# A change to a kernel

A Trainium2 kernel in raw Bass. Each change is traced through the code before it is run; then its result is given, and at the end why.

## The inputs

From the reference program:

~~~python
D_MODEL = 1024
BATCH = 1
SEQ = 256
DEPTH = 1
MEM_LEN = 256
ATT_HEADS = 8
ATT_HEAD_DIM = 64
ATT_WIDTH = ATT_HEADS * ATT_HEAD_DIM
MOBA_BLOCK = 256
MOBA_TOPK = 3
QUERY_CHUNK = 32
REL_BUCKETS = 32
REL_MAX_DIST = 128
CONV_WIDTH = D_MODEL // 2
CONV_K = 3
XATT_HEADS = 4
XATT_HEAD_DIM = 128
XATT_WIDTH = XATT_HEADS * XATT_HEAD_DIM
N_BRANCH = 3
N_EXPERTS = 32
TOP_K = 4
D_EXPERT = D_MODEL
SWIGLU_LIMIT = 7.0
SWIGLU_ALPHA = 1.702
ROUTE_BLOCK = 128
EPS = 1e-5
NEG = -1e30
IN_COLS = 3 * ATT_WIDTH + 3 * CONV_WIDTH + XATT_WIDTH + N_BRANCH * D_MODEL
kernel_name = "hybrid_moba_shortconv_xattn_moe"
_drawn_inputs = setup_inputs
def setup_inputs(seed: int = 0) -> dict:
    key = jax.random.key(seed)
    ks = jax.random.split(key, 24)
    f32 = jnp.float32
    L = DEPTH
    def nrm(k, shape, fan_in):
        return jax.random.normal(k, shape, f32) * (fan_in ** -0.5)
    def gain(k, shape):
        return 1.0 + 0.05 * jax.random.normal(k, shape, f32)
    return {
        "x": jax.random.normal(ks[0], (BATCH, SEQ, D_MODEL), f32),
        "mem": jax.random.normal(ks[1], (BATCH, MEM_LEN, D_MODEL), f32),
        "rel_bias": 0.3 * jax.random.normal(ks[2], (REL_BUCKETS, ATT_HEADS), f32),
        "norm_mix_g": gain(ks[3], (L, D_MODEL)),
        "w_in": nrm(ks[4], (L, D_MODEL, IN_COLS), D_MODEL),
        "b_gate": 0.1 * jax.random.normal(ks[5], (L, N_BRANCH, D_MODEL), f32),
        "conv_w": nrm(ks[6], (L, CONV_K, CONV_WIDTH), CONV_K),
        "norm_mem_g": gain(ks[7], (L, D_MODEL)),
        "w_mem_kv": nrm(ks[8], (L, D_MODEL, 2 * XATT_WIDTH), D_MODEL),
        "w_br_att": nrm(ks[9], (L, ATT_WIDTH, D_MODEL), ATT_WIDTH),
        "w_br_conv": nrm(ks[10], (L, CONV_WIDTH, D_MODEL), CONV_WIDTH),
        "w_br_xatt": nrm(ks[11], (L, XATT_WIDTH, D_MODEL), XATT_WIDTH),
        "w_out": nrm(ks[12], (L, D_MODEL, D_MODEL), D_MODEL),
        "norm_ffn_g": gain(ks[13], (L, D_MODEL)),
        "w_router": nrm(ks[14], (L, D_MODEL, N_EXPERTS), D_MODEL),
        "b_router": 0.01 * jax.random.normal(ks[15], (L, N_EXPERTS), f32),
        "w_gu": nrm(ks[16], (L, N_EXPERTS, D_MODEL, 2 * D_EXPERT), D_MODEL),
        "b_gu": 0.01 * jax.random.normal(ks[17], (L, N_EXPERTS, 2 * D_EXPERT), f32),
        "w_down": nrm(ks[18], (L, N_EXPERTS, D_EXPERT, D_MODEL), D_EXPERT),
        "b_down": 0.01 * jax.random.normal(ks[19], (L, N_EXPERTS, D_MODEL), f32),
        "norm_final_g": gain(ks[20], (D_MODEL,)),
    }
def setup_inputs(seed=0):
    import zlib
    import numpy as np
    out = dict(_drawn_inputs(seed))
    spreads = {}
    factors = {'norm_mem_g': 3.748, 'b_router': 3.136, 'b_gu': 8.0, 'b_down': 8.0}
    for name, (base, spread) in spreads.items():
        noise = np.random.default_rng([zlib.crc32(name.encode()), seed]).standard_normal(out[name].shape)
        drawn = base * np.exp(spread * noise) if base else spread * noise
        out[name] = __import__('jax').numpy.asarray(drawn.astype(out[name].dtype))
    for name, factor in factors.items():
        out[name] = (out[name] * factor).astype(out[name].dtype)
    return out
~~~

## The kernel

This version passes the check below. Parts that the changes do not touch are left out, as marked.

~~~python
import concourse.bass as bass
from concourse import mybir
import numpy as np
import math
from contextlib import ExitStack
P = 128
D = 1024
S = 256
M = 256
ATT_H, ATT_D = 8, 64
X_H, X_D = 4, 128
CONV = 512
E = 32
# ... lines 14 to 20 left out
F = D
KC = D // P
TT = S // P
# ... lines 24 to 27 left out
RING = 16
PIECE = 2048
# ... lines 30 to 35 left out
GROUPS = [(b, w, half) for b, w in BRANCHES for half in range(2)]
N_PROJ = len(PROJ)
FIRST_HEAD = N_PROJ - ATT_H
N_MIX = N_PROJ + 3 * len(GROUPS) + 4
# ... lines 40 to 49 left out
C_ID, C_TRI, C_SLOT, C_HALF, C_PICK = 0, P, 2 * P, 3 * P, 4 * P
C_KEPT = C_PICK + STEPS + 1
# ... lines 52 to 76 left out
def build(nc, a, out, scratch, ctx):
# ... lines 78 to 83 left out
    AX = mybir.AxisListType
    def sb(name, shape, dt=fp32):
        return nc.alloc_sbuf_tensor(name, shape, dt)
    at_of = {}
    def region(name, shape):
        tensor = sb(name, shape)
        at_of[name] = nc.sbuf_base - 4 * math.prod(shape[1:])
        return tensor
    def rounded(name, shape, where, at):
        return nc.alloc_sbuf_tensor_at(name, shape, fp32r, offset=at_of[where] + 4 * at)
    ring = region("ring", [P, RING, PIECE])
    dring = region("dring", [P, DRING, PIECE])
    region_x = region("region_x", [P, 2048])
    region_h = region("region_h", [P, 2048])
# ... lines 98 to 107 stand in the diff
    norm = sb("norm", [P, 4, 8])
    more_i32 = sb("more_i32", [1, 1], i32)
    best_u = sb("best_u", [P, TT, 8], u32)
    ident = consts[:, C_ID:C_ID + P]
    before = consts[:, C_TRI:C_TRI + P]
    slot_no = consts[:, C_SLOT:C_SLOT + P]
    half_of = consts[:, C_HALF:C_HALF + P]
    pick = consts[:, C_PICK:C_KEPT]
    g_mix, g_mem, g_ffn = cols[:, 0:8], cols[:, 8:16], cols[:, 16:24]
    b_gate = cols[:, 24:48]
    conv_w = cols[:, 48:60]
    top, negtop, sums = stats[:, 0], stats[:, 1], stats[:, 2]
    w_high = [rounded(f"w_high{n}", [P, PIECE], "ring", (13 + n) * PIECE) for n in range(3)]
    w_low = [rounded(f"w_low{n}", [P, PIECE], "ring", n * PIECE) for n in range(MIX_RING)]
    hT = dring[:, 0, :].rearrange("p (c t) -> p c t", c=KC)
    hT_low = rounded("hT_low", [P, KC, S], "dring", 0)
    hT_high = rounded("hT_high", [P, KC, S], "dring", PIECE)
    memT = dring[:, 2, :].rearrange("p (c t) -> p c t", c=KC)
    memT_low = rounded("memT_low", [P, KC, M], "dring", 2 * PIECE)
    memT_high = rounded("memT_high", [P, KC, M], "dring", 3 * PIECE)
    qk = dring[:, 2, :].rearrange("p (c t) -> p c t", c=8)
    y_att_high = rounded("y_att_high", [P, 4, S], "dring", 2 * PIECE)
    y_att_low = rounded("y_att_low", [P, 4, S], "dring", 2 * PIECE + 1024)
    merged = dring[:, 3, :].rearrange("p (c t) -> p c t", c=KC)
    merged_low = rounded("merged_low", [P, KC, S], "dring", 3 * PIECE)
    merged_high = rounded("merged_high", [P, KC, S], "region_r", 0)
# ... lines 134 to 136 left out
    y_x_high = rounded("y_x_high", [P, X_H, S], "region_x", 0)
    y_x_low = rounded("y_x_low", [P, X_H, S], "region_x", 1024)
    x2 = mem_nat
# ... lines 140 to 142 left out
    x_again = x_nat
    h2 = x_nat
    squares = ring[:, 13, :].rearrange("p (t d) -> p t d", t=TT)
# ... lines 146 to 148 left out
    y_conv_low = rounded("y_conv_low", [P, 4, S], "region_r", 3072)
    y_conv_high = rounded("y_conv_high", [P, 4, S], "ring", 12 * PIECE)
    z = region_r[:, 4096:4096 + 4 * (S + 2)].rearrange("p (c t) -> p c t", c=4)
    vx = ring[:, 12, 1024:2048].rearrange("p (t c) -> p t c", t=TT)
    flip = region_r[:, 3072:3072 + P]
    sig = [region_r[:, 5128 + 512 * n:5640 + 512 * n] for n in range(2)]
    rows = region_r[0:60, 5128:5256]
# ... lines 156 to 179 stand in the diff
    gain_out = ring[:, 8, 0:D]
    rank = region_r[:, 5508:5572].rearrange("p (t e) -> p t e", t=TT)
    small = region_r[:, 5572:5588]
    w_rt = region_r[:, 5588:5844].rearrange("p (c e) -> p c e", c=KC)
    b_rt = region_r[:, 5844:5876]
    wexpT = region_r[0:E, 5876:6132]
    bank = [nc.alloc_psum_tensor(f"bank{n}", [P, 512], fp32) for n in range(8)]
    acc = [bank[0:2], bank[2:4]]
    gate_ps, lin_ps, tr_ps, y_ps = bank[4], bank[5], bank[6], bank[7]
    def sem(name):
        return ctx.enter_context(nc.semaphore(name))
# ... lines 191 to 197 stand in the diff
    pieces_used, downs_used = sem("pieces_used"), sem("downs_used")
# ... lines 199 to 206 stand in the diff
    conv_high, conv_parts, y_att_high_ready = sem("conv_high"), sem("conv_parts"), sem("y_att_high_ready")
    merged_high_ready, merged_parts = sem("merged_high_ready"), sem("merged_parts")
# ... lines 209 to 221 stand in the diff
    block = ctx.enter_context(nc.Block())
    @block.sync
    def _(sp):
        def mixer_piece(p, src, chunks):
            if p >= MIX_RING:
                sp.wait_ge(pieces_used, p - MIX_RING + 1)
            q = mixer_slot(p)
            sp.dma_start(ring[:, q, :].rearrange("p (c n) -> p c n", c=chunks), src).then_inc(piece_in[q], 16)
        sp.dma_start(table_hot, a["table_hot"]).then_inc(table_in, 16)
        for t in range(TT):
            sp.dma_start(mem_nat[:, t, :], a["mem"][0, t * P:(t + 1) * P, :]).then_inc(mem_in[t], 16)
        sp.dma_start(rows, a["rows"]).then_inc(rows_in, 16)
        sp.dma_start(consts[:, :], a["consts"][:, 0:C_KEPT]).then_inc(rows_in, 16)
        for t in range(TT):
            sp.dma_start(x_nat[:, t, :], a["x"][0, t * P:(t + 1) * P, :]).then_inc(x_in[t], 16)
        sp.dma_start(flip, a["consts"][:, C_KEPT:]).then_inc(flip_in, 16)
        p = 0
        for name, col in PROJ:
            if p == 3:
                sp.wait_ge(bias_in, 16)
            mixer_piece(p, a[name][0, :, col:col + 256].rearrange("(c p) n -> p c n", p=P), KC)
            p += 1
        for b, name, half in GROUPS:
# ... lines 245 to 253 left out
        sp.wait_ge(y_att_sb, ATT_H // 2 + X_H)
        sp.dma_start(x_again, a["x"][0].rearrange("(t p) d -> p t d", p=P)).then_inc(x_again_in, 16)
        def expert_up(expert, slot0, uses, chunks=range(KC)):
            for c in chunks:
                if uses is not None:
                    sp.wait_ge(pieces_used, uses + c)
# ... lines 260 to 262 left out
        def expert_down(expert, uses):
            for j in range(DRING):
                if uses is not None:
                    sp.wait_ge(downs_used, uses + j)
                sp.dma_start(dring[:, j, :].rearrange("p (c n) -> p c n", c=2),
                             a["w_down"][0, bass.ds(expert, 1), j * 256:(j + 1) * 256, :]
                             .rearrange("e (c p) n -> p (e c) n", p=P)).then_inc(down_in[j], 16)
        expert_up(0, 8, N_MIX - MIX_RING + 1, range(MIX_RING - 8))
        expert_up(1, 0, N_MIX - 7)
        expert_up(0, 8, None, range(MIX_RING - 8, KC))
        expert_down(0, None)
        sp.wait_ge(passes_ready, 1)
        more = sp.value_load(more_i32[0:1, 0:1], min_val=0, max_val=PASSES - 1)
        with sp.Fori(0, more * (E // 2) + (E // 2 - 1 - IN_ORDER)) as i:
            expert_up((i * 2 + 2) % E, 8, i * 16 + (N_MIX - RING + 17))
            expert_down((i * 2 + 1) % E, i * 8 + 1)
            expert_up((i * 2 + 3) % E, 0, i * 16 + (N_MIX - RING + 25))
            expert_down((i * 2 + 2) % E, i * 8 + 5)
        ups, downs = more * (KC * E) + (N_MIX - RING + 1), more * (DRING * E) + (1 - DRING)
        e0 = E - 2 * IN_ORDER
        expert_down(e0 - 1, downs + DRING * (e0 - 1))
        with sp.Fori(0, IN_ORDER) as i:
            for u in range(2):
                e = i * 2 + (e0 + u)
# ... lines 287 to 292 stand in the diff
            sp.dma_start(out[0, t * P:(t + 1) * P, :], x2[:, t, :]).then_inc(out_done, 16)
        sp.wait_ge(out_done, 16 * TT)
    @block.gpsimd
    def _(pool):
        pool.wait_ge(dist_sb, 1)
# ... lines 298 to 313 stand in the diff
        act.activation(norm[:, 0, 4:6], norm[:, 0, 2:4], ACT.Sqrt)
        def square_sums(src, into, n, t):
            act.activation(into[:, t, :], src[:, t, :], ACT.Square, accum_out=norm[:, n, t:t + 1]).then_inc(sq_done, 1)
        def root(n):
            act.wait_ge(mean_done, n + 2)
            act.activation(norm[:, n, 4:6], norm[:, n, 2:4], ACT.Sqrt).then_inc(root_done, 1)
        def w_high_part(p):
            if p >= N_MIX:
# ... lines 322 to 324 left out
            if p >= 3:
                act.wait_ge(pieces_used, p - 2)
            act.activation(w_high[p % 3][:, :], ring[:, q, :], ACT.Copy).then_inc(w_high_ready, 1)
        def act_high_part(u, src, dst):
            act.wait_ge(gained, u + 1)
            t, half = u % 4 // 2, u % 2
            cut = (slice(None), slice(4 * half, 4 * half + 4), slice(t * P, (t + 1) * P))
            act.activation(dst[cut], src[cut], ACT.Copy).then_inc(act_high, 1)
# ... lines 333 to 336 left out
        act.wait_ge(sq_done, TT)
# ... lines 338 to 342 left out
        act.wait_ge(sq_done, 2 * TT)
# ... lines 344 to 347 left out
        def exp(hh):
# ... lines 349 to 354 left out
            else:
                act.wait_ge(probsT_done, hh - 1)
                for n in range(TT):
                    cut = slice(n * 256, n * 256 + 256)
# ... lines 359 to 362 left out
        def probsT_copy(hh):
            act.wait_ge(probsT_done, hh + 1)
            n = 384 if hh < ATT_H else 512
            act.activation(probsT[hh % 2][:, 0:n], bank[4][:, 0:n], ACT.Copy).then_inc(probsT_sb, 1)
        def pv_high(hh):
# ... lines 368 to 372 left out
            act.activation(dst, bank[5][:, 0:256], ACT.Copy).then_inc(y_att_high_ready, 1)
# ... lines 374 to 380 left out
        for p in range(N_PROJ):
# ... lines 382 to 385 left out
            if PROJ[p][0] == "w_in" and CB <= PROJ[p][1] < CC:
                k = (PROJ[p][1] - CB) // P
                act.wait_ge(proj_sb, p + 1)
                act.activation(y_conv_high[:, k:k + 2, :], y_conv[:, k:k + 2, :], ACT.Copy).then_inc(conv_high, 1)
            heads(p - FIRST_HEAD)
        def sigmoid(n):
            b, _, half = GROUPS[n // 2]
            act.wait_ge(pieces_used, N_PROJ + 3 * (n // 2) + n % 2 + 1)
            if n >= 2:
                act.wait_ge(merged_sb, n - 1)
            for k in range(2):
                tile = b * 8 + half * 4 + (n % 2) * 2 + k
# ... lines 398 to 400 left out
        def merged_high_part(n):
# ... lines 402 to 404 left out
            act.wait_ge(merged_sb, n + 1)
            act.activation(merged_high[:, tile:tile + 2, :], merged[:, tile:tile + 2, :], ACT.Copy)\
                .then_inc(merged_high_ready, 1)
        for g in range(len(GROUPS)):
# ... lines 409 to 412 left out
            sigmoid(2 * g + 1)
            w_high_part(p + 4)
            heads(ATT_H + 2 * g + 1)
            merged_high_part(2 * g)
# ... lines 417 to 424 stand in the diff
        for t in range(TT):
            last = act.activation(elog[:, t, :], logit[:, t, :], ACT.Exp, bias=small[:, t:t + 1])
        last.then_inc(router_exp, 1)
        act.wait_ge(passes_ready, 1)
        more = act.value_load(more_i32[0:1, 0:1], min_val=0, max_val=PASSES - 1)
        with act.Fori(0, more * (E // 2) + E // 2) as i:
            for u in range(2):
                s = i * 2 + u
                act.wait_ge(g_ready, s + 1)
                act.activation(sg, g_sb, ACT.Sigmoid, scale=ALPHA).then_inc(sig_ready, 1)
                act.wait_ge(scaT_done, s + 1)
                act.wait_ge(y_ready, s + 1)
                act.activation(unused, y_ps[:, 0:TT * P], ACT.Copy, accum_out=w_slot).then_inc(w_slot_ready, 1)
                act.wait_ge(hidT_done, s + 1)
                act.activation(hidT, tr_ps[:, :], ACT.Copy).then_inc(hidT_sb, 1)
                act.wait_ge(downs_used, (s + 1) * DRING)
                act.wait_ge(w_slot_ready, s + 1)
# ... lines 442 to 447 stand in the diff
            act.wait_ge(mean_done, 5 + t)
            act.activation(norm[:, 3, 4 + t:5 + t], norm[:, 3, 2 + t:3 + t], ACT.Sqrt).then_inc(root_done, 1)
    @block.vector
    def _(dve):
        steps = [0]
        def link(ins):
            steps[0] += 1
# ... lines 455 to 461 stand in the diff
            dve.tensor_scalar(norm[:, n, 2:4], norm[:, n, 0:2], 1.0 / D, EPS, ALU.mult, ALU.add).then_inc(mean_done, 1)
            dve.wait_ge(root_done, n + 1)
            link(dve.reciprocal(norm[:, n, 6:8], norm[:, n, 4:6]))
        def normalise(n, src, dst, done):
            for t in range(TT):
                dve.tensor_scalar(dst[:, t, :], src[:, t, :], norm[:, n, 6 + t:7 + t], None, ALU.mult).then_inc(done, 1)
        def with_gain(ps, gain, dst, half, t, done):
            g4 = gain[:, 4 * half:4 * half + 4].unsqueeze(2).broadcast_to([P, 4, P])
            dve.tensor_tensor(dst[:, 4 * half:4 * half + 4, t * P:(t + 1) * P],
                              ps[:, :].rearrange("p (c t) -> p c t", c=4), g4, ALU.mult).then_inc(done, 1)
# ... lines 472 to 475 left out
        def act_low_parts(u0, src, high, low):
            for u in range(u0, u0 + 4):
                dve.wait_ge(act_high, u + 1)
                t, half = u % 4 // 2, u % 2
                cut = (slice(None), slice(4 * half, 4 * half + 4), slice(t * P, (t + 1) * P))
                dve.tensor_tensor(low[cut], src[cut], high[cut].bitcast(fp32), ALU.subtract).then_inc(hT_parts, 1)
        def w_low_part(p):
            if p >= N_MIX:
# ... lines 484 to 500 left out
        def projection(u):
            dve.wait_ge(pieces_used, u + 1)
# ... lines 503 to 514 left out
            elif col >= CU:
                k = (col - CU) // P
                dve.wait_ge(proj_sb, u - 1)
                ins = dve.tensor_tensor(z[:, k:k + 2, 2:], ps, z[:, k:k + 2, 2:], ALU.mult)
# ... lines 519 to 521 left out
            else:
                k = (col - CB) // P
                ins = dve.tensor_tensor(y_conv[:, k:k + 2, :], ps, y_conv[:, k:k + 2, :], ALU.mult)
# ... lines 525 to 533 left out
        def head_top(hh):
            dve.wait_ge(scores_done, hh + 1)
            ps, pr = bank[2 + hh % 2], probs[hh % 2]
            if hh < ATT_H:
# ... lines 538 to 542 left out
                dve.scalar_tensor_tensor(pr[:, 256:384], ps[:, 256:384], ATT_D ** -0.5, bias[:, hh, 128:256],
                                         ALU.mult, ALU.add).then_inc(att_scores_read, 1)
# ... lines 545 to 551 left out
            dve.tensor_scalar(negtop[:, hh, :], top[:, hh, :], -scale, None, ALU.mult).then_inc(top_ready, 1)
        def head_norm(hh):
# ... lines 554 to 559 left out
            last.then_inc(probs_ready, 1)
# ... lines 561 to 573 left out
        for p in range(N_PROJ):
# ... lines 575 to 587 left out
            if PROJ[p - 1][0] == "w_in" and CB <= PROJ[p - 1][1] < CC:
                k = (PROJ[p - 1][1] - CB) // P
                dve.wait_ge(conv_high, k // 2 + 1)
                dve.tensor_tensor(y_conv_low[:, k:k + 2, :], y_conv[:, k:k + 2, :],
                                  y_conv_high[:, k:k + 2, :].bitcast(fp32), ALU.subtract).then_inc(conv_parts, 1)
            if p >= FIRST_HEAD:
                head_top(p - FIRST_HEAD)
        def combine(n):
# ... lines 596 to 599 left out
            if n % 2:
                dve.wait_ge(pieces_used, N_PROJ + 3 * g + 3)
            else:
                dve.wait_ge(branch_done, g + 1)
            if g < 2:
                dve.tensor_tensor(dst, bank[6 + n % 2][:, :], sig[n % 2], ALU.mult).then_inc(merged_sb, 1)
            else:
                link(dve.tensor_tensor(sig[n % 2], bank[6 + n % 2][:, :], sig[n % 2], ALU.mult))
                dve.wait_ge(merged_sb, n)
                dve.tensor_tensor(dst, dst, sig[n % 2], ALU.add).then_inc(merged_sb, 1)
        def merged_low_part(n):
# ... lines 611 to 614 left out
            dve.tensor_tensor(merged_low[:, tile:tile + 2, :], merged[:, tile:tile + 2, :],
                              merged_high[:, tile:tile + 2, :].bitcast(fp32), ALU.subtract).then_inc(merged_parts, 1)
        for g in range(len(GROUPS)):
# ... lines 618 to 625 left out
                if u == 0:
                    w_low_part(p + 4)
                    combine(2 * g)
            merged_low_part(2 * g)
            combine(2 * g + 1)
# ... lines 631 to 653 stand in the diff
        dve.max_index(best_u[:, 0, :], best[:, 0, :], logit[:, 0, :])
        link(dve.max_index(best_u[:, 1, :], best[:, 1, :], logit[:, 1, :]))
        link(dve.tensor_copy(best_i, best_u[:, :, :]))
        for k in range(TOPK):
            for t in range(TT):
                if k == 0:
                    last = dve.tensor_scalar(mask[:, t, :], slot_no[:, 0:E], best_i[:, t, 0:1], None, ALU.is_equal)
                else:
                    last = dve.scalar_tensor_tensor(mask[:, t, :], slot_no[:, 0:E], best_i[:, t, k:k + 1],
                                                    mask[:, t, :], ALU.is_equal, ALU.add)
# ... lines 664 to 672 stand in the diff
            for b in range(PASSES):
                last = dve.tensor_scalar(wexp[:, t, b * E:(b + 1) * E], elog[:, t, :], small[:, 4 + t:5 + t], None, ALU.mult)
        dve.memset(wexp[:, :, STEPS:], 0.0)
# ... lines 676 to 693 stand in the diff
            last.then_inc(gat_ready, 1)
        def scatter_matrix(s):
            for t in range(TT):
                last = dve.tensor_scalar(sca[:, t, :], slot_no, place[:, t, bass.ds(s, 1)], wexp[:, t, bass.ds(s, 1)],
                                         ALU.is_equal, ALU.mult)
            last.then_inc(sca_ready, 1)
        def bias_selector(s):
# ... lines 701 to 719 stand in the diff
        more = dve.value_load(more_i32[0:1, 0:1], min_val=0, max_val=PASSES - 1)
        with dve.Fori(0, more * (E // 2) + E // 2) as i:
            for u in range(2):
                s = i * 2 + u
                dve.wait_ge(gathered, s + 1)
                gather_matrix(s + 1)
                dve.wait_ge(pieces_used, (s + 1) * KC + N_MIX)
                dve.tensor_scalar(g_sb, gate_ps[:, :], LIMIT, None, ALU.min).then_inc(g_ready, 1)
                dve.tensor_scalar(hid, lin_ps[:, :], LIMIT, -LIMIT, ALU.min, ALU.max).then_inc(up_read, 1)
                dve.wait_ge(g_ready, s + 1)
                dve.wait_ge(up_read, s + 2)
                dve.scalar_tensor_tensor(hid, hid, 1.0, g_sb, ALU.add, ALU.mult).then_inc(hid_half, 1)
                dve.wait_ge(hid_half, s + 1)
                dve.wait_ge(sig_ready, s + 1)
                dve.tensor_tensor(hid, hid, sg, ALU.mult).then_inc(hid_ready, 1)
                dve.wait_ge(w_slot_ready, s + 1)
                dve.wait_ge(scattered, s + 1)
                dve.tensor_scalar(scaT[:, :, :].rearrange("p t s -> p (t s)"), y_ps[:, 0:TT * P], 0.0, None, ALU.not_equal)\
                    .then_inc(scaT_sb, 1)
                bias_selector(s + 1)
                dve.wait_ge(gathered, s + 2)
                dve.tensor_tensor(xg, tr_ps[:, :].rearrange("p (c s) -> p c s", c=KC),
                                  g_ffn.unsqueeze(2).broadcast_to([P, KC, SLOTS]), ALU.mult).then_inc(xg_sb, 1)
# ... lines 743 to 747 left out
                dve.scalar_tensor_tensor(y_parts[0:64, 512:1024], y_ps[64:128, :], w_slot[64:128, :],
                                         y_parts[64:128, 512:1024].bitcast(fp32), ALU.mult, ALU.subtract)\
                    .then_inc(y_ready, 1)
        dve.wait_ge(acc_done, 1)
        dve.wait_ge(final_gain_in, 16)
        for t in range(TT):
            for half in range(2):
                cut = slice(half * 512, half * 512 + 512)
                last = dve.tensor_tensor(x2[:, t, cut], acc[t][half][:, :], x2[:, t, cut], ALU.add)
            last.then_inc(sum_ready, 1)
        for t in range(TT):
            dve.wait_ge(sq_done, 3 * TT + t + 1)
            dve.tensor_scalar(norm[:, 3, 2 + t:3 + t], norm[:, 3, t:t + 1], 1.0 / D, EPS, ALU.mult, ALU.add)\
                .then_inc(mean_done, 1)
            dve.wait_ge(root_done, 4 + t)
# ... lines 763 to 766 left out
    def _(pe):
        mm, transpose = pe.matmul, pe.transpose
# ... lines 769 to 775 left out
        def transposed(src, u, out_bank, done):
            t, half = u // 2, u % 2
            for c in range(4):
                last = transpose(out_bank[:, c * P:(c + 1) * P], src[:, t, (4 * half + c) * P:(4 * half + c + 1) * P], ident)
            last.then_inc(done, 1)
        pe.wait_ge(table_in, 16)
        mm(bank[3][0:ATT_H, 0:TOEP], table, hot, start=True, stop=True).then_inc(dist_done, 1)
        pe.wait_ge(rows_in, 16 * 2)
        transpose(bank[2][:, 0:60], rows, ident[0:60, 0:60]).then_inc(cols_done, 1)
# ... lines 785 to 787 left out
        def projection(u):
# ... lines 789 to 794 left out
            for k in range(2):
                dst, cut = bank[u % 2][:, k * 256:k * 256 + 256], slice(k * P, k * P + P)
# ... lines 797 to 800 left out
            last.then_inc(pieces_used, 1)
        def scores(hh):
            dst = bank[2 + hh % 2]
            if hh < ATT_H:
# ... lines 805 to 811 left out
                mm(dst[:, 256:384], q[:, 0:P], k[:, 0:P], start=True, stop=True).then_inc(scores_done, 1)
# ... lines 813 to 821 left out
        def probs_transposed(hh):
            pe.wait_ge(probs_ready, hh + 1)
# ... lines 824 to 876 left out
        def gate_logits(n):
# ... lines 878 to 887 left out
            last.then_inc(pieces_used, 1)
        def branch(g, second):
# ... lines 890 to 892 left out
            if b == 1:
                pe.wait_ge(conv_parts, 2)
            else:
                pe.wait_ge(y_att_sb, ATT_H // 2 + (X_H if b == 2 else 0))
            if g:
                pe.wait_ge(merged_sb, 2 * g - 1 + second)
            for k in range(2):
                at = (2 * second + k) * P
                for c in range(4):
                    last = product(bank[6 + second][:, k * 256:k * 256 + 256], w, y,
                                   (slice(None), c, slice(at, at + P)), (slice(None), c, slice(0, S)), c == 0, c == 3)
            last.then_inc(pieces_used if second else branch_done, 1)
# ... lines 905 to 914 left out
        for j in range(4):
            pe.wait_ge(merged_parts, 2 if j < 2 else 4)
            w = parts(N_MIX - 4 + j, 2)
            for k in range(2):
                c = 2 * j + k
                for t in range(TT):
                    for half in range(2):
                        last = product(bank[2 + 2 * t + half][:, :], (merged_high, merged_low), w,
# ... lines 923 to 958 stand in the diff
                for t in range(TT):
# ... lines 960 to 973 stand in the diff
                s = i * 2 + u
                slot0 = 8 if u == 0 else 0
                pe.wait_ge(sel_ready, s + 1)
                pe.wait_ge(up_read, s + 1)
                for k, ps in enumerate((gate_ps, lin_ps)):
                    mm(ps[:, :], sel[:, :], b_parts[:, k * 512:k * 512 + 512], start=True, stop=False)
                pe.wait_ge(xg_sb, s + 1)
                for c in range(KC):
                    pe.wait_ge(piece_in[slot0 + c], i * 16 + 16 * (loads_before(slot0 + c) + 1))
                    for k, ps in enumerate((gate_ps, lin_ps)):
                        for half in range(2):
                            last = mm(ps[64 * half:64 * half + 64, :], xg[:, c, :],
                                      ring[:, slot0 + c, k * F + half * 512:k * F + half * 512 + 512],
                                      start=False, stop=(c == KC - 1))
# ... lines 988 to 994 stand in the diff
                last.then_inc(scaT_done, 1)
                pe.wait_ge(hidT_sb, s + 1)
                gather(s + 1)
                pe.wait_ge(hid_ready, s + 1)
                pe.wait_ge(xg_sb, s + 2)
                for c in range(4):
                    last = transpose(tr_ps[:, c * P:(c + 1) * P], hid[:, c * P:(c + 1) * P], ident)
                last.then_inc(hidT_done, 1)
                pe.wait_ge(hidT_sb, s + 2)
                pe.wait_ge(scaT_sb, s + 2)
                pe.wait_ge(w_slot_ready, s + 1)
                for c in range(KC):
                    if c % 2 == 0:
                        pe.wait_ge(down_in[c // 2], (s + 1) * 16)
                    lhsT = hidT[:, (c % 4) * P + 64 * (c // 4):(c % 4) * P + 64 * (c // 4) + 64]
                    for half in range(2):
                        at = (c % 2) * D + half * 512
                        last = mm(y_ps[64 * half:64 * half + 64, :], lhsT, dring[:, c // 2, at:at + 512],
# ... lines 1013 to 1021 stand in the diff
def kernel(**inputs):
    import numpy as _np
    import concourse.bacc as _bacc
    from concourse import mybir as _mybir
    from concourse.bass_utils import run_bass_kernel_spmd as _run
    nc = _bacc.Bacc("TRN2", target_bir_lowering=False, num_devices=1)
    given = {name: _np.ascontiguousarray(inputs[name]) for name in _INS}
    given["consts"], hot = shape_constants()
    given["rows"] = _np.concatenate([given.pop(k).reshape(-1, P) for k in
# ... lines 1031 to 1036 stand in the diff
        args[name] = nc.dram_tensor(f"in_{name}_dram", value.shape, _mybir.dt.from_np(value.dtype), kind="ExternalInput").ap()
    out = nc.dram_tensor("out_0_dram", (1, S, D), _mybir.dt.float32, kind="ExternalOutput").ap()
    scratch = nc.dram_tensor("bias_scratch", [ATT_H, 384], _mybir.dt.float32, kind="Internal").ap()
    trunk_layer(nc, args, out, scratch)
    r = _run(nc, [arrays], core_ids=[0])
    return r.results[0]["out_0_dram"]
~~~

## The check

Each version is built for the chip and then run in the instruction-level simulator with its race detector on. The run must end, and the outputs must be finite and agree with the reference within bounds. A version can fail by a data race, a semaphore race, a deadlock, NaN or inf, wrong values, a read of memory that it has not written, or a refusal by the build. The simulator fills memory that was never written with NaN and refuses most reads of bytes that still belong to an earlier tile.

## Change 1, to the kernel above

~~~diff
--- before.py
+++ after.py
@@ -98,10 +98,12 @@
     region_r = region("region_r", [P, 6152])
     scaT = rounded("scaT", [P, TT, P], "region_r", 5000)
     sel = rounded("sel", [P, P], "region_r", 5256)
-    b_parts = rounded("b_parts", [P, 1024], "region_r", 0)
+    b_parts = rounded("b_parts", [P, 1024], "region_r", 2048)
     y_parts = sb("y_parts", [P, 1024], fp32r)
     consts = sb("consts", [P, C_KEPT])
-    ones = sb("ones", [P, P])
+    counting = sb("counting", [P, 2, P], mybir.dt.bfloat16)
+    mask = nc.alloc_sbuf_tensor_at("mask", [P, TT, E], mybir.dt.bfloat16,
+                                   offset=at_of["region_r"] + 4 * 5384)
     cols = sb("cols", [P, 60])
     zero = sb("zero", [P, 2])
     stats = sb("stats", [P, 3, HEADS, 2])
@@ -156,24 +158,23 @@
     table_hot = region_r[0:BUCKETS + 1, 5256:5264 + TOEP]
     table, hot = table_hot[:, 0:ATT_H], table_hot[:, ATT_H:]
     bias_of_dist = region_r[0:ATT_H, 5650:5650 + TOEP]
-    squares2 = region_r[:, 2048:4096].rearrange("p (t d) -> p t d", t=TT)
-    b_gu = region_r[:, 0:1024]
-    b_down = region_r[0:E, 1024:2048]
-    hidT = region_r[:, 1024:1536]
-    xg = region_r[:, 2048:2560].rearrange("p (c s) -> p c s", c=KC)
-    g_sb = region_r[:, 2560:3072]
-    sg = region_r[:, 3072:3584]
-    hid = region_r[:, 3584:4096]
-    h2T = region_r[:, 2048:4096].rearrange("p (c t) -> p c t", c=KC)
+    squares2 = region_r[:, 3072:4096].unsqueeze(1).broadcast_to([P, TT, D])
+    b_gu = region_r[:, 4096:5120]
+    b_down = ring[0:E, 9, 0:D]
+    xg = region_r[:, 0:512].rearrange("p (c s) -> p c s", c=KC)
+    g_sb = region_r[:, 512:1024]
+    sg = region_r[:, 1024:1536]
+    hid = region_r[:, 1536:2048]
+    hidT = region_r[:, 3072:3584]
+    x2T = region_r[:, 0:2048].rearrange("p (c t) -> p c t", c=KC)
+    logit_parts = region_r[:, 4096:4352]
     place = region_r[:, 4096:4096 + 2 * (STEPS + 1)].rearrange("p (t s) -> p t s", t=TT)
     wexp = region_r[:, 4354:4354 + 2 * (STEPS + 1)].rearrange("p (t s) -> p t s", t=TT)
     gat = region_r[:, 4612:4612 + TT * SLOTS].rearrange("p (t s) -> p t s", t=TT)
     sca = region_r[:, 4740:4740 + TT * P].rearrange("p (t s) -> p t s", t=TT)
     w_slot = region_r[:, 6132:6133]
-    unused = region_r[:, 1536:1536 + TT * P]
+    unused = region_r[:, 3584:3584 + TT * P]
     logit = region_r[:, 5316:5380].rearrange("p (t e) -> p t e", t=TT)
-    mask = region_r[:, 5380:5444].rearrange("p (t e) -> p t e", t=TT)
-    hit = region_r[:, 5444:5476]
     best = region_r[:, 5476:5492].rearrange("p (t k) -> p t k", t=TT)
     best_i = region_r[:, 5492:5508].rearrange("p (t k) -> p t k", t=TT)
     elog = region_r[:, 4612:4676].rearrange("p (t e) -> p t e", t=TT)
@@ -191,7 +192,7 @@
     x_in = [sem(f"x_in{t}") for t in range(TT)]
     mem_in = [sem(f"mem_in{t}") for t in range(TT)]
     table_in, flip_in, rows_in, bias_in, scratch_out = sem("table_in"), sem("flip_in"), sem("rows_in"), sem("bias_in"), sem("scratch_out")
-    x_again_in, expert_bias_in, router_in = sem("x_again_in"), sem("expert_bias_in"), sem("router_in")
+    x_again_in, b_gu_in, b_down_in, router_in = sem("x_again_in"), sem("b_gu_in"), sem("b_down_in"), sem("router_in")
     final_gain_in, out_done = sem("final_gain_in"), sem("out_done")
     piece_in = [sem(f"piece_in{n}") for n in range(RING)]
     down_in = [sem(f"down_in{n}") for n in range(DRING)]
@@ -199,8 +200,8 @@
     cols_done, dist_done, bias_flipped = sem("cols_done"), sem("dist_done"), sem("bias_flipped")
     hT_done, scores_done = sem("hT_done"), sem("scores_done")
     probsT_done, pv_done, branch_done = sem("probsT_done"), sem("pv_done"), sem("branch_done")
-    h2T_done, logits_done, rank_done = sem("h2T_done"), sem("logits_done"), sem("rank_done")
-    wexpT_done, acc_open, acc_done = sem("wexpT_done"), sem("acc_open"), sem("acc_done")
+    x2T_done, logit_parts_done, logits_done, rank_done = sem("x2T_done"), sem("logit_parts_done"), sem("logits_done"), sem("rank_done")
+    wexpT_done, acc_done = sem("wexpT_done"), sem("acc_done")
     gathered, scaT_done, hidT_done, scattered = sem("gathered"), sem("scaT_done"), sem("hidT_done"), sem("scattered")
     w_high_ready, w_low_ready = sem("w_high_ready"), sem("w_low_ready")
     gained, act_high, hT_parts = sem("gained"), sem("act_high"), sem("hT_parts")
@@ -209,13 +210,15 @@
     cols_sb, dist_sb, mean_done, normed = sem("cols_sb"), sem("dist_sb"), sem("mean_done"), sem("normed")
     bias_sb = sem("bias_sb")
     proj_sb, att_scores_read, top_ready = sem("proj_sb"), sem("att_scores_read"), sem("top_ready")
-    probs_ready, merged_sb, x2_sb, h2_sb, h2T_sb = sem("probs_ready"), sem("merged_sb"), sem("x2_sb"), sem("h2_sb"), sem("h2T_sb")
+    probs_ready, merged_sb, x2_sb, h2_sb = sem("probs_ready"), sem("merged_sb"), sem("x2_sb"), sem("h2_sb")
+    x2T_sb, logit_parts_sb, w_rt_ready, counting_ready = sem("x2T_sb"), sem("logit_parts_sb"), sem("w_rt_ready"), sem("counting_ready")
     best_ready, mask_sb, weights_sb, wexpT_sb = sem("best_ready"), sem("mask_sb"), sem("weights_sb"), sem("wexpT_sb")
     passes_ready = sem("passes_ready")
     gat_ready, sca_ready, sel_ready, xg_sb = sem("gat_ready"), sem("sca_ready"), sem("sel_ready"), sem("xg_sb")
     g_ready, up_read, hid_half, hid_ready = sem("g_ready"), sem("up_read"), sem("hid_half"), sem("hid_ready")
-    b_parts_ready, scaT_sb, y_ready = sem("b_parts_ready"), sem("scaT_sb"), sem("y_ready")
+    scaT_sb, y_ready = sem("scaT_sb"), sem("y_ready")
     sum_ready, fin_sb, dve_step = sem("sum_ready"), sem("fin_sb"), sem("dve_step")
+    x2T_copied = sem("x2T_copied")
     sq_done, root_done, exp_done, probsT_sb = sem("sq_done"), sem("root_done"), sem("exp_done"), sem("probsT_sb")
     y_att_sb, gates_sb, router_exp = sem("y_att_sb"), sem("gates_sb"), sem("router_exp")
     sig_ready, hidT_sb, w_slot_ready, y_high = sem("sig_ready"), sem("hidT_sb"), sem("w_slot_ready"), sem("y_high")
@@ -287,6 +290,7 @@
                 expert_up(e, 8 * (1 - u), ups + e * KC)
                 expert_down(e, downs + e * DRING)
         sp.wait_ge(pieces_used, more * (KC * E) + (KC * (E - 1) + N_MIX))
+        sp.dma_start(b_down, a["b_down"][0]).then_inc(b_down_in, 16)
         sp.dma_start(gain_out, a["norm_final_g"].unsqueeze(0).broadcast_to([P, D])).then_inc(final_gain_in, 16)
         for t in range(TT):
             sp.wait_ge(fin_sb, t + 1)
@@ -298,16 +302,11 @@
         pool.dma_start(scratch[:, 0:TOEP], bias_of_dist).then_inc(scratch_out, 16)
         pool.wait_ge(scratch_out, 16)
         pool.dma_start(bias, bass.AP(scratch.tensor, 0, [[1, P], [384, ATT_H], [1, 2 * P]])).then_inc(bias_in, 16)
+        pool.wait_ge(conv_parts, 2)
+        pool.dma_start(b_gu, a["b_gu"]).then_inc(b_gu_in, 16)
         pool.wait_ge(merged_sb, 2 * len(GROUPS))
         pool.dma_start(w_rt, a["w_router"][0].rearrange("(c p) e -> p c e", p=P)).then_inc(router_in, 16)
         pool.dma_start(b_rt, a["b_router"].broadcast_to([P, E])).then_inc(router_in, 16)
-        pool.wait_ge(pieces_used, N_MIX)
-        for q in range(4):
-            half = q % 2
-            pool.dma_start(b_gu[q * E:(q + 1) * E, :].rearrange("e (k n) -> e k n", k=2),
-                           a["b_gu"][0].rearrange("e (k h n) -> e k h n", k=2, h=2)[:, :, half, :])\
-                .then_inc(expert_bias_in, 16)
-        pool.dma_start(b_down, a["b_down"][0]).then_inc(expert_bias_in, 16)
     @block.scalar
     def _(act):
         act.wait_ge(mean_done, 1)
@@ -417,8 +416,15 @@
             w_high_part(p + 5)
             merged_high_part(2 * g + 1)
         w_high_part(N_MIX - 1)
-        for t in range(TT):
-            act.wait_ge(x2_sb, t + 1)
+        act.wait_ge(root_done, 2)
+        act.activation(norm[:, 2, 4:6], norm[:, 1, 2:4], ACT.Sqrt)
+        for u in range(2):
+            act.wait_ge(x2T_done, u + 1)
+            act.activation(x2T[:, 4 * u:4 * u + 4, 0:P], bank[6 + u][:, :].rearrange("p (c t) -> p c t", c=4), ACT.Copy)\
+                .then_inc(x2T_copied, 1)
+        for t in range(TT):
+            act.wait_ge(x2_sb, 2 * t + 2)
+            act.wait_ge(sq_done, 2 * TT + t)
             square_sums(x2, squares2, 2, t)
         root(2)
         act.wait_ge(best_ready, 1)
@@ -442,6 +448,7 @@
                 act.activation(y_parts[0:64, 0:512], y_ps[0:64, :], ACT.Copy, scale=w_slot[0:64, :])
                 act.activation(y_parts[64:128, 512:1024], y_ps[64:128, :], ACT.Copy, scale=w_slot[64:128, :])\
                     .then_inc(y_high, 1)
+        act.activation(norm[:, 3, 4:6], norm[:, 1, 2:4], ACT.Sqrt)
         for t in range(TT):
             act.wait_ge(sum_ready, t + 1)
             square_sums(x2, h2, 3, t)
@@ -455,7 +462,7 @@
             ins.then_inc(dve_step, 1)
             dve.wait_ge(dve_step, steps[0])
         dve.memset(norm[:, 0, 2:4], 1.0).then_inc(mean_done, 1)
-        dve.memset(ones[:, :], 1.0)
+        dve.memset(counting[:, 1, :], 1.0)
         dve.memset(z[:, :, 0:2], 0.0)
         def rstd(n):
             dve.wait_ge(sq_done, TT * (n + 1))
@@ -631,23 +638,38 @@
             w_low_part(p + 5)
             merged_low_part(2 * g + 1)
         w_low_part(N_MIX - 1)
+        dve.wait_ge(b_gu_in, 16)
+        dve.tensor_copy(b_parts[0:64, :], b_gu[0:64, :])
+        link(dve.tensor_copy(y_parts[64:128, :], b_gu[64:128, :]))
+        link(dve.tensor_tensor(b_parts[64:128, :], b_gu[64:128, :], y_parts[64:128, :].bitcast(fp32), ALU.subtract))
+        dve.wait_ge(router_in, 32)
+        dve.tensor_tensor(w_rt, w_rt, g_ffn.unsqueeze(2).broadcast_to([P, KC, E]), ALU.mult).then_inc(w_rt_ready, 1)
+        dve.tensor_copy(counting[:, 0, :], before).then_inc(counting_ready, 1)
+        link(dve.memset(zero[:, :], 0.0))
+        dve.tensor_copy(scaT[:, :, :].rearrange("p t s -> p (t s)"), zero[:, 0:1].broadcast_to([P, TT * P])).then_inc(scaT_sb, 1)
+        dve.tensor_copy(y_parts[:, :], zero[:, 0:1].broadcast_to([P, 1024])).then_inc(y_ready, 1)
+        dve.memset(stats[:, 0, 0:1, :], 0.0).then_inc(hidT_sb, 1)
+        dve.memset(stats[:, 1, 0:1, :], 0.0).then_inc(up_read, 1)
+        dve.tensor_scalar(sel[:, :], half_of, pick[:, 0:1], None, ALU.mult).then_inc(sel_ready, 1)
         dve.wait_ge(x_again_in, 16)
         dve.wait_ge(pieces_used, N_MIX)
         for t in range(TT):
             for half in range(2):
                 cut = slice(half * 512, half * 512 + 512)
-                last = dve.tensor_tensor(x2[:, t, cut], bank[2 + 2 * t + half][:, :], x_again[:, t, cut], ALU.add)
-            last.then_inc(x2_sb, 1)
+                dve.tensor_tensor(x2[:, t, cut], bank[2 + 2 * t + half][:, :], x_again[:, t, cut], ALU.add).then_inc(x2_sb, 1)
+        for u in range(2):
+            dve.wait_ge(x2T_done, u + 3)
+            dve.tensor_copy(x2T[:, 4 * u:4 * u + 4, P:2 * P], bank[u][:, :].rearrange("p (c t) -> p c t", c=4))\
+                .then_inc(x2T_sb, 1)
+        for t in range(TT):
+            dve.wait_ge(logit_parts_done, t + 1)
+            dve.tensor_copy(logit_parts[:, t * P:(t + 1) * P], bank[4][:, t * P:(t + 1) * P]).then_inc(logit_parts_sb, 1)
         rstd(2)
-        dve.wait_ge(x2_sb, TT)
-        normalise(2, x2, h2, h2_sb)
-        for u in range(4):
-            dve.wait_ge(h2T_done, u + 1)
-            with_gain(bank[(6, 7, 0, 1)[u]], g_ffn, h2T, u % 2, u // 2, h2T_sb)
-        dve.wait_ge(router_in, 32)
         dve.wait_ge(logits_done, 1)
-        link(dve.tensor_tensor(logit, bank[4][:, 0:TT * E].rearrange("p (t e) -> p t e", t=TT),
-                               b_rt.unsqueeze(1).broadcast_to([P, TT, E]), ALU.add))
+        for t in range(TT):
+            last = dve.scalar_tensor_tensor(logit[:, t, :], bank[5][:, t * E:(t + 1) * E], norm[:, 2, 6 + t:7 + t], b_rt,
+                                            ALU.mult, ALU.add)
+        link(last)
         dve.max(best[:, 0, :], logit[:, 0, :])
         link(dve.max(best[:, 1, :], logit[:, 1, :]))
         dve.tensor_scalar(small[:, 0:2], best[:, :, 0], -1.0, None, ALU.mult).then_inc(best_ready, 1)
@@ -664,9 +686,11 @@
             if k < TOPK - 1:
                 link(last)
         last.then_inc(mask_sb, 1)
+        dve.wait_ge(x2_sb, 2 * TT)
+        normalise(2, x2, h2, h2_sb)
         dve.wait_ge(router_exp, 1)
         dve.wait_ge(mask_sb, 1)
-        link(dve.tensor_tensor(elog, elog, mask, ALU.mult))
+        link(dve.tensor_tensor(elog, elog, mask[:, :, :], ALU.mult))
         link(dve.tensor_reduce(small[:, 2:4], elog, AX.X, ALU.add))
         link(dve.reciprocal(small[:, 4:6], small[:, 2:4]))
         for t in range(TT):
@@ -676,18 +700,16 @@
         last = dve.memset(place[:, :, STEPS:], -1.0)
         last.then_inc(weights_sb, 1)
         dve.wait_ge(rank_done, 1)
-        link(dve.scalar_tensor_tensor(rank, bank[5][:, 0:TT * E].rearrange("p (t e) -> p t e", t=TT), 1.0, mask,
+        link(dve.scalar_tensor_tensor(rank, bank[4][:, 0:TT * E].rearrange("p (t e) -> p t e", t=TT), 1.0, mask[:, :, :],
                                       ALU.add, ALU.mult))
         for b in range(PASSES):
             dve.tensor_scalar(place[:, :, b * E:(b + 1) * E], rank, -1.0 - SLOTS * b, None, ALU.add)
-        link(dve.tensor_reduce(small[:, 6:7], bank[5][:, TT * E:(TT + 1) * E], AX.X, ALU.max))
+        link(dve.tensor_reduce(small[:, 6:7], bank[4][:, TT * E:(TT + 1) * E], AX.X, ALU.max))
         link(dve.tensor_scalar(small[:, 7:8], small[:, 6:7], float(SLOTS), None, ALU.is_gt))
         for b in range(2, PASSES):
             link(dve.scalar_tensor_tensor(small[:, 6 + b:7 + b], small[:, 6:7], float(SLOTS * b),
                                           small[:, 5 + b:6 + b], ALU.is_gt, ALU.add))
         dve.tensor_copy(more_i32[0:1, 0:1], small[0:1, 5 + PASSES:6 + PASSES]).then_inc(passes_ready, 1)
-        dve.wait_ge(wexpT_done, 1)
-        dve.tensor_copy(wexpT, bank[6][0:E, 0:TT * P]).then_inc(wexpT_sb, 1)
         def gather_matrix(s):
             for t in range(TT):
                 last = dve.tensor_scalar(gat[:, t, :], slot_no[:, 0:SLOTS], place[:, t, bass.ds(s, 1)], None, ALU.is_equal)
@@ -701,19 +723,8 @@
             dve.tensor_scalar(sel[:, :], half_of, pick[:, bass.ds(s, 1)], None, ALU.mult).then_inc(sel_ready, 1)
         gather_matrix(0)
         scatter_matrix(0)
-        bias_selector(0)
-        dve.wait_ge(acc_open, 1)
-        dve.wait_ge(expert_bias_in, 16 * 5)
-        dve.tensor_copy(b_parts[0:64, :], b_gu[0:64, :])
-        link(dve.tensor_copy(y_parts[64:128, :], b_gu[64:128, :]))
-        dve.tensor_tensor(b_parts[64:128, :], b_gu[64:128, :], y_parts[64:128, :].bitcast(fp32), ALU.subtract)\
-            .then_inc(b_parts_ready, 1)
-        dve.wait_ge(b_parts_ready, 1)
-        link(dve.memset(zero[:, :], 0.0))
-        dve.tensor_copy(scaT[:, :, :].rearrange("p t s -> p (t s)"), zero[:, 0:1].broadcast_to([P, TT * P])).then_inc(scaT_sb, 1)
-        dve.tensor_copy(y_parts[:, :], zero[:, 0:1].broadcast_to([P, 1024])).then_inc(y_ready, 1)
-        dve.memset(hidT[:, 0:2], 0.0).then_inc(hidT_sb, 1)
-        dve.memset(g_sb[:, 0:2], 0.0).then_inc(up_read, 1)
+        dve.wait_ge(wexpT_done, 1)
+        dve.tensor_copy(wexpT, bank[7][0:E, 0:TT * P]).then_inc(wexpT_sb, 1)
         dve.wait_ge(gathered, 1)
         dve.tensor_tensor(xg, tr_ps[:, :].rearrange("p (c s) -> p c s", c=KC),
                           g_ffn.unsqueeze(2).broadcast_to([P, KC, SLOTS]), ALU.mult).then_inc(xg_sb, 1)
@@ -923,36 +934,41 @@
                                        (slice(None), c, slice(t * P, (t + 1) * P)),
                                        (slice(None), k, slice(half * 512, half * 512 + 512)), c == 0, c == KC - 1)
             last.then_inc(pieces_used, 1)
+        def scatter(start, stop):
+            for t in range(TT):
+                for half in range(2):
+                    last = mm(acc[t][half][:, :], scaT[:, t, :], y_parts[:, half * 512:half * 512 + 512],
+                              start=start, stop=stop)
+            return last
         pe.wait_ge(merged_sb, 12)
         pe.wait_ge(gates_sb, 12)
         for u in range(4):
-            pe.wait_ge(h2_sb, u // 2 + 1)
-            transposed(h2, u, bank[(6, 7, 0, 1)[u]], h2T_done)
-        pe.wait_ge(h2T_sb, 4)
-        pe.wait_ge(router_in, 32)
-        pe.wait_ge(x2_sb, TT)
-        for t in range(TT):
+            pe.wait_ge(x2_sb, u + 1)
+            transposed(x2, u, bank[(6, 7, 0, 1)[u]], x2T_done)
+        pe.wait_ge(w_rt_ready, 1)
+        for t in range(TT):
+            pe.wait_ge(x2T_sb if t else x2T_copied, 2)
             for c in range(KC):
-                last = mm(bank[4][:, t * E:(t + 1) * E], h2T[:, c, t * P:(t + 1) * P], w_rt[:, c, :],
-                          start=(c == 0), stop=(c == KC - 1))
+                at = 32 * (c % 4)
+                last = mm(bank[4][at:at + 32, t * P:(t + 1) * P], w_rt[:, c, :], x2T[:, c, t * P:(t + 1) * P],
+                          start=(c < 4), stop=(c >= 4))
+            last.then_inc(logit_parts_done, 1)
+        for t in range(TT):
+            pe.wait_ge(logit_parts_sb, t + 1)
+            last = mm(bank[5][:, t * E:(t + 1) * E], logit_parts[:, t * P:(t + 1) * P], pick[:, 0:E], start=True, stop=True)
         last.then_inc(logits_done, 1)
+        pe.wait_ge(scaT_sb, 1)
+        pe.wait_ge(y_ready, 1)
+        pe.wait_ge(x2T_sb, 2)
+        scatter(True, False)
+        pe.wait_ge(counting_ready, 1)
         pe.wait_ge(mask_sb, 1)
-        mm(bank[5][:, 0:E], before, mask[:, 0, :], start=True, stop=True)
-        mm(bank[5][:, E:2 * E], ones[:, :], mask[:, 0, :], start=True, stop=False)
-        mm(bank[5][:, E:2 * E], before, mask[:, 1, :], start=False, stop=True)
-        mm(bank[5][:, 2 * E:3 * E], ones[:, :], mask[:, 0, :], start=True, stop=False)
-        mm(bank[5][:, 2 * E:3 * E], ones[:, :], mask[:, 1, :], start=False, stop=True).then_inc(rank_done, 1)
-        pe.wait_ge(weights_sb, 1)
-        for t in range(TT):
-            last = mm(bank[6][0:E, t * P:(t + 1) * P], wexp[:, t, 0:E], ident, start=True, stop=True)
-        last.then_inc(wexpT_done, 1)
-        pe.wait_ge(wexpT_sb, 1)
-        pe.wait_ge(expert_bias_in, 16 * 5)
-        for t in range(TT):
-            for half in range(2):
-                last = mm(acc[t][half][:, :], wexpT[:, t * P:(t + 1) * P], b_down[:, half * 512:half * 512 + 512],
-                          start=True, stop=False)
-        last.then_inc(acc_open, 1)
+        triangle, ones = counting[:, 0, :], counting[:, 1, :]
+        mm(bank[4][:, 0:E], triangle, mask[:, 0, :], start=True, stop=True)
+        mm(bank[4][:, E:2 * E], ones, mask[:, 0, :], start=True, stop=False)
+        mm(bank[4][:, E:2 * E], triangle, mask[:, 1, :], start=False, stop=True)
+        mm(bank[4][:, 2 * E:3 * E], ones, mask[:, 0, :], start=True, stop=False)
+        mm(bank[4][:, 2 * E:3 * E], ones, mask[:, 1, :], start=False, stop=True).then_inc(rank_done, 1)
         def gather(s):
             pe.wait_ge(gat_ready, s + 1)
             for c in range(KC):
@@ -960,14 +976,13 @@
                     last = mm(tr_ps[:, c * SLOTS:(c + 1) * SLOTS], h2[:, t, c * P:(c + 1) * P], gat[:, t, :],
                               start=(t == 0), stop=(t == TT - 1))
             last.then_inc(gathered, 1)
-        def scatter(stop):
-            for t in range(TT):
-                for half in range(2):
-                    last = mm(acc[t][half][:, :], scaT[:, t, :], y_parts[:, half * 512:half * 512 + 512],
-                              start=False, stop=stop)
-            return last
+        pe.wait_ge(h2_sb, TT)
         gather(0)
-        pe.wait_ge(b_parts_ready, 1)
+        pe.wait_ge(weights_sb, 1)
+        for t in range(TT):
+            last = mm(bank[7][0:E, t * P:(t + 1) * P], wexp[:, t, 0:E], ident, start=True, stop=True)
+        last.then_inc(wexpT_done, 1)
+        pe.wait_ge(wexpT_sb, 1)
         more = pe.value_load(more_i32[0:1, 0:1], min_val=0, max_val=PASSES - 1)
         with pe.Fori(0, more * (E // 2) + E // 2) as i:
             for u in range(2):
@@ -988,7 +1003,7 @@
                     last.then_inc(pieces_used, 1)
                 pe.wait_ge(y_ready, s + 1)
                 pe.wait_ge(scaT_sb, s + 1)
-                scatter(False).then_inc(scattered, 1)
+                scatter(False, False).then_inc(scattered, 1)
                 pe.wait_ge(sca_ready, s + 1)
                 for t in range(TT):
                     last = transpose(y_ps[:, t * P:(t + 1) * P], sca[:, t, :], ident)
@@ -1013,9 +1028,14 @@
                                   start=(c == 0), stop=(c == KC - 1))
                     if c % 2:
                         last.then_inc(downs_used, 1)
+        pe.wait_ge(b_down_in, 16)
+        for t in range(TT):
+            for half in range(2):
+                mm(acc[t][half][:, :], wexpT[:, t * P:(t + 1) * P], b_down[:, half * 512:half * 512 + 512],
+                   start=False, stop=False)
         pe.wait_ge(y_ready, more * E + (E + 1))
         pe.wait_ge(scaT_sb, more * E + (E + 1))
-        scatter(True).then_inc(acc_done, 1)
+        scatter(False, True).then_inc(acc_done, 1)
 _INS = ["x", "mem", "rel_bias", "norm_mix_g", "w_in", "b_gate", "conv_w", "norm_mem_g", "w_mem_kv",
         "w_br_att", "w_br_conv", "w_br_xatt", "w_out", "norm_ffn_g", "w_router", "b_router",
         "w_gu", "b_gu", "w_down", "b_down", "norm_final_g"]
@@ -1031,6 +1051,8 @@
                                      ("norm_mix_g", "norm_mem_g", "norm_ffn_g", "b_gate", "conv_w")])
     future = _np.full((1, ATT_H), NEG, _np.float32)
     given["table_hot"] = _np.concatenate([_np.concatenate([given.pop("rel_bias"), future]), hot], axis=1)
+    rows = given["b_gu"].reshape(E, 2, 2, F // 2).transpose(2, 0, 1, 3).reshape(2 * E, F)
+    given["b_gu"] = _np.concatenate([rows, rows])
     arrays, args = {}, {}
     for name, value in given.items():
         arrays[f"in_{name}_dram"] = value
~~~

### Trace

1. The hunks in the diff's order.
   - Buffers: `b_parts` moves to region_r 2048..3072. `ones` becomes bf16 `counting`. `mask` becomes bf16 at word 5384.
   - Views: `squares2` becomes a broadcast over 3072..4096. `b_gu` is 4096..5120, and `b_down` is ring slot 9. `xg`, `g_sb`, `sg`, `hid` fill 0..2048. `hidT` is 3072..3584 and `unused` 3584..3840. `x2T` is 0..2048 and `logit_parts` 4096..4352. `logit` stays at 5316..5380.
   - Semaphores: `expert_bias_in`, `h2T_*`, `acc_open` and `b_parts_ready` go. `b_gu_in`, `b_down_in`, `x2T_*`, `logit_parts_*`, `w_rt_ready` and `counting_ready` come.
   - SP: `b_down` loads after the last piece. Pool: one `b_gu` DMA after `conv_parts` 2.
   - ACT: two spare Sqrt calls, copies of banks 6 and 7 to `x2T`, and per-tile square sums.
   - DVE: expert setup, with the first `sel`, moves before the router. x2 is counted per half. There are new `x2T` and `logit_parts` copies, logits are scaled by the norm, and the rank is read from bank 4.
   - PE: transposes x2, forms logits in four quadrants of bank 4 and then in bank 5, opens the accumulators with zeros, and adds `b_down` at the end.
   - Host: `b_gu` is arranged as 128 rows.

2. `b_gu` and `b_parts`. The DMA to 4096..5120 overlays `z` (4096..5128). Pool waits `conv_parts` 2, and each increment comes from a DVE subtract that follows the `y_conv` products in program order. The lines where those products read `z` are partly left out. DVE then waits `b_gu_in` 16 for a single DMA. The host array is rows twice, 64 plus 64, so it has shape [128, 1024]. The two high copies and the low subtract keep their order through `link`. `scaT` (5000..5256) overlaps the last 120 words of `b_gu`, but it is written after the linked subtract. This closes on printed lines.

3. Early increments. `scaT_sb`, `y_ready`, `hidT_sb`, `up_read` and `sel_ready` each reach 1 before the expert loop. `scatter(True, False)` waits for the first two, and the trip s=0 waits for the same value 1, so zeros are added again. `up_read` now comes from a memset of `stats`, and s=0 waits `up_read` 1. The counts agree with `s + 1`, with `up_read` s+2 after the loop's own increment, and with the final waits of E+1 plus passes. No cycle appears here.

4. Does the early `sel` survive until it is used? `sel = rounded("sel", [P, P], "region_r", 5256)` covers words 5256..5384. `logit = region_r[:, 5316:5380]` lies inside it, over columns 60..123. The new DVE order writes `sel` with `sel_ready` 1, then later writes `logit[:, t, :]` by `scalar_tensor_tensor`. The old `bias_selector(0)`, which came after the router, is removed. PE at s=0 waits only `sel_ready` 1 and runs `mm(ps[:, :], sel[:, :], b_parts...)`. Output rows 60..123 therefore take router logits in place of selector entries, and expert 0 gets a wrong bias in most of its second half. The values stay finite. At s=1 `bias_selector(1)` rewrites `sel`. This is a certain fault. `mask` at 5384 clears `sel`, but `logit` does not.

5. x2 and its transposes. `x2_sb` rises once per half, to 4. Transpose u takes t=u//2 and half=u%2, and waits u+1. It writes banks 6, 7, 0, 1, after `merged_sb` 12 and `gates_sb` 12. ACT copies banks 6 and 7 and DVE copies 0 and 1. `x2T` overlays `merged_high`; PE's last reads of that precede `pieces_used` N_MIX, then the transposes. `x2T_done` orders PE's writes before each copy, and the two copying engines, ACT and DVE, share no bank here.

6. The four-quadrant logits. For t=0, chunk c writes `bank[4][at:at + 32, 0:128]` with at=32*(c%4). Chunks 0..3 start and 4..7 stop, one pair per quadrant. Bits are cleared per bank and quadrant on the PSUM page of the Trainium skill, so c=1 does not disturb c=0. The start for t=1 comes after t=0's group is complete. Accumulation is sound. K=128 and M=32 with the output at 0/32/64/96 is a legal column tile.

7. Who touches bank 4 between those two tiles? PE ends t=0 with `last.then_inc(logit_parts_done, 1)`. For t=1 it waits only `pe.wait_ge(x2T_sb if t else x2T_copied, 2)` and writes bank 4 columns 128..255 in all four quadrants. DVE runs `dve.wait_ge(logit_parts_done, t + 1)` with t=0, then `tensor_copy(logit_parts[:, 0:P], bank[4][:, 0:P])`, on all 128 partitions.
   - Does anything hold PE's t=1 until that copy is done? `logit_parts_sb` is incremented by the copy, but PE first waits for it in the next loop, after both tiles.
   - Does anything hold DVE's first copy until t=1 is written? It asks for 1, not 2.
   - `x2T_sb` 2 comes from the DVE instruction just before the copy. It orders only what came earlier.

8. Do the two overlap in time? Once `x2T_sb` is 2 and `logit_parts_done` is 1, both sides are free at once, whichever came last. PE has eight matmuls of bank 4 to issue while DVE reads 128 columns of it. The Trainium skill's PSUM page states that a TensorE write and a VectorE read of one bank and quadrant raise `PSUM_COLLISION`, at disjoint columns as well, and says to guard by bank and quadrant rather than address. The columns differ, but the bank and quadrants are the same. This is an unordered bank conflict.

9. Remaining PSUM use. Bank 5 is read by DVE only after `logits_done`, with both tiles written. `scatter(True, False)` opens banks 0..3 after `x2T_sb` 2, and the x2 adds from 2 and 3 are done by `x2_sb` 4. The rank goes to bank 4 after `mask_sb`, past both `logit_parts` copies. `gather(0)` uses bank 6 and `wexpT` bank 7, both after `x2T_copied` 2, and `wexpT_sb` precedes the loop. These are ordered.

10. Operands and memory. `counting` and `mask` are both bf16, so the rank matmuls have like operands and hold exact small integers; DVE converts on write. `logit_parts` times `pick[:, 0:E]` sums four quadrants if `pick` holds k%32; its definition is left out. `place` and `wexp` overwrite `logit_parts` after `logits_done`. `hidT` and `unused` follow `squares2` on ACT. `xg` and `hid` overlay `x2T` after its PE reads, through `gathered`. `b_down` in slot 9 follows the last `pieces_used`, and PE waits `b_down_in` 16. The broadcast `squares2` is sliced to one [P, D] row per call. Growth in space is negative or small.

11. Two faults stand. The bank 4 conflict comes first: it happens at the router, before any expert, and the dependencies make the overlap all but certain. The clobbered `sel` is certain in effect but shows only later, at PE's first read of it. If the detector judged by bytes alone, the clobbered `sel` would be what is met. The forecast is a race on PSUM bank 4, with the clobbered `sel` second.

Verdict before the run: it fails with a data race (chance of passing: 4 in 100).

### Result

The version failed with a data race.

~~~text
PsumBankConflict: PSUM bank conflict (core 0): PE WRITE(bank4) and the earlier DVE READ(bank4) both use PSUM bank 4, partitions 0-31, and nothing orders them: the earlier instruction is DVE instruction #239 and engine PE is only synchronized with DVE instructions through #238.
Prior Instruction I-1523 : DVE TensorCopy wait:S[logit_parts_done]>=1 out=[dt.float32@region_r_set+4096:[[6152, 128], [1, 128]]] in=[dt.float32@bank4_set:[[512, 128], [1, 128]]]  update:S[logit_parts_sb]++1
Current Instruction I-3929 :  PE Matmult wait:S[x2T_sb]>=2 out=[dt.float32@bank4_set+128:[[512, 32], [1, 128]]] in=[dt.float32@region_r_set+128:[[6152, 128], [1, 128]], dt.float32@region_r_set+5588:[[6152, 128], [1, 32]]] start_tensor_calc=True stop_tensor_calc=False tile_size=(128, 32) tile_position=(0, 0) 
~~~

## Trying a fix

Steps 7 and 8 found the conflict: PE's I-3929 writes bank4+128 while DVE #239 (I-1523) reads bank4, and x2T_sb reaches only #238. PE's second tile must wait for logit_parts_sb 1. Step 4's overwrite of sel is mended too: logit takes rank's still unused words.

~~~diff
--- before.py
+++ after.py
@@ -175,5 +175,5 @@
     w_slot = region_r[:, 6132:6133]
     unused = region_r[:, 3584:3584 + TT * P]
-    logit = region_r[:, 5316:5380].rearrange("p (t e) -> p t e", t=TT)
+    logit = region_r[:, 5508:5572].rearrange("p (t e) -> p t e", t=TT)
     best = region_r[:, 5476:5492].rearrange("p (t k) -> p t k", t=TT)
     best_i = region_r[:, 5492:5508].rearrange("p (t k) -> p t k", t=TT)
@@ -949,4 +949,6 @@
         for t in range(TT):
             pe.wait_ge(x2T_sb if t else x2T_copied, 2)
+            if t:
+                pe.wait_ge(logit_parts_sb, t)
             for c in range(KC):
                 at = 32 * (c % 4)
~~~

The first copy needs only logit_parts_done 1, which PE gives before the new wait, so no cycle arises. Words 5508..5572 miss sel, mask, best and small. DVE writes rank there only after router_exp, when ACT's last reads of logit are over, and after its own max_index calls. No space is added. The remaining risk is a later fault that the early stop hid, perhaps one resting on left-out lines. Chance of passing: 83 in 100.

The patched version passed the check.

The run confirms that the two edits together pass; neither was run alone, and the patched version was not run on a chip. The wait cures the bank conflict, because PE's second tile now follows DVE's first copy. It gives up the overlap of that tile's matmuls with the copy. The early `sel` write stays. That moving `logit` cures the overwrite rests on the printed offsets and the `router_exp` wait.

## Why change 1 failed

The rule that decides the case is on the Trainium skill's PSUM page: guard by bank and quadrant, not by address. Before the change both tiles were in bank 4 too, but one `logits_done` was posted after both, and DVE read only then. A chip is exposed too: the page measured `PSUM_COLLISION` (status 1004) and mostly wrong reads. This kernel on a chip: not run.

The trace in hindsight. Steps 7 and 8 decided it. Step 10 is wrong on `wexp`: it starts at word 4354, past `logit_parts` (4096..4352), so of the two only `place` overwrites it. The `pieces_used` wait before the `b_down` load is also 8 short of the final count, which is enough for slot 9 because the last expert reads slots 0..7. Step 9's "only" passes over the x2 add that reads bank 5 before `x2_sb` 4, which is ordered. Step 4's "waits only `sel_ready` 1" leaves out `pe.wait_ge(up_read, s + 1)`, but that increment is early too and does not protect `sel`. None of these bears on the verdict.

Step 4's second fault recounts: `logit` starts at 5316 - 5256 = 60 inside `sel` and covers its columns 60..123. The failing run does not show it, because the race stopped that run first. The patched version lacks it: `logit` now lies at 5508..5572, outside `sel`, in the words that `rank` takes after `router_exp`. The overwrite alone was not run.

Step 2 rested partly on left-out reads of `z`, so its last sentence, that it closes on printed lines, is false. Step 10 rested on the left-out contents of `pick`.

To carry over. When a one-shot PSUM handoff is split into per-tile handoffs, check that the producer's next tile either uses another bank, or other 32-partition quadrants of the same bank, or waits for an increment posted by the reader or by something ordered after it. A wait on the reader's preceding instruction does not cover the read, and disjoint columns do not help.
